# A change to a kernel

A Trainium2 kernel in Tile. Each change is traced through the code before it is run; then its result is given, and at the end why.

## The inputs

From the reference program:

~~~python
D_MODEL = 1024
BATCH = 1
SEQ = 256
DEPTH = 1
N_MIXERS = 3
GRID_W = 64
DEEPNORM_ALPHA = (2 * DEPTH) ** 0.25
DEEPNORM_BETA = (8 * DEPTH) ** -0.25
LN_EPS = 1e-5
GLA_HEADS = 4
GLA_KEY_DIM = D_MODEL // 2
GLA_VAL_DIM = D_MODEL
GLA_HEAD_K = GLA_KEY_DIM // GLA_HEADS
GLA_HEAD_V = GLA_VAL_DIM // GLA_HEADS
GLA_GATE_RANK = 16
GLA_TAU = 16.0
GLA_CHUNK = 64
GLA_NORM_EPS = 1e-6
GLA_IN_WIDTH = 2 * GLA_KEY_DIM + 2 * GLA_VAL_DIM + 2 * GLA_GATE_RANK
HYENA_ORDER = 2
HYENA_POS_EMB = 33
HYENA_FILTER_HIDDEN = 64
HYENA_DECAY_TARGET = 1e-2
HYENA_FAST_DECAY = 0.3
HYENA_SLOW_DECAY = 1.5
HYENA_WINDOW_SHIFT = 0.05
HYENA_FILTER_INIT = 0.05
NA_HEAD_DIM = 32
NA_HEADS = D_MODEL // NA_HEAD_DIM
NA_WIN_ROWS = 8
NA_WIN_COLS = 16
NA_QUERY_COLS = 16
NA_BAND_COLS = NA_WIN_COLS + NA_QUERY_COLS
N_EXPERTS = 32
TOP_K = 4
MOE_D_FF = D_MODEL
SWIGLU_ALPHA = 1.702
SWIGLU_LIMIT = 7.0
N_GLA_LAYERS = len(range(0, DEPTH, N_MIXERS))
N_NA_LAYERS = len(range(2, DEPTH, N_MIXERS))
~~~

The reference program's inputs, by name, type and shape:

~~~text
x: float32 [1, 256, 1024]
ln1_g: float32 [1, 1024]
ln1_b: float32 [1, 1024]
ln2_g: float32 [1, 1024]
ln2_b: float32 [1, 1024]
gla_w_in: float32 [1, 1024, 3104]
gla_gate_w2: float32 [1, 2, 16, 512]
gla_gate_b: float32 [1, 2, 512]
gla_norm_g: float32 [1, 256]
gla_w_out: float32 [1, 1024, 1024]
hy_w_in: float32 [0, 1024, 3072]
hy_b_in: float32 [0, 3072]
hy_conv_w: float32 [0, 3, 3072]
hy_conv_b: float32 [0, 3072]
hy_ffn_w1: float32 [0, 33, 64]
hy_ffn_b1: float32 [0, 64]
hy_sin_freq: float32 [0, 2, 64]
hy_ffn_w2: float32 [0, 64, 64]
hy_ffn_b2: float32 [0, 64]
hy_ffn_w3: float32 [0, 64, 4096]
hy_filt_bias: float32 [0, 2, 1024]
hy_w_out: float32 [0, 1024, 1024]
hy_b_out: float32 [0, 1024]
na_w_in: float32 [0, 1024, 3072]
na_b_in: float32 [0, 3072]
na_rpb: float32 [0, 32, 15, 31]
na_w_out: float32 [0, 1024, 1024]
na_b_out: float32 [0, 1024]
moe_router_w: float32 [1, 1024, 32]
moe_router_b: float32 [1, 32]
moe_w_gu: float32 [1, 32, 1024, 2048]
moe_b_gu: float32 [1, 32, 2048]
moe_w_down: float32 [1, 32, 1024, 1024]
moe_b_down: float32 [1, 32, 1024]
~~~

## The kernel

This version passes the check below.

~~~python
import concourse.bass as bass
import concourse.tile as tile
from concourse import mybir
from concourse._compat import with_exitstack
F32 = mybir.dt.float32
BF = mybir.dt.bfloat16
I32 = mybir.dt.int32
U32 = mybir.dt.uint32
U8 = mybir.dt.uint8
AF = mybir.ActivationFunctionType
OP = mybir.AluOpType
AX = mybir.AxisListType
L, D, P = 256, 1024, 128
H, DK, DV = 4, 128, 256
NE, TOPK, CAP = 32, 4, 64
WIN = 3104
ALPHA = 2.0 ** 0.25
NSLOT = 23
NCH = 12
@with_exitstack
def encoder_kernel(ctx, tc, x, ln1_g, ln1_b, ln2_g, ln2_b, w_in, gate_w2, gate_b, norm_g, w_out,
                   router_w, router_b, w_gu, b_gu, w_down, b_down, out):
    nc = tc.nc
    dve, act, pe, pool, sync = nc.vector, nc.scalar, nc.tensor, nc.gpsimd, nc.sync
    ring = ctx.enter_context(tc.tile_pool(name="ring", bufs=1))
    fixed = ctx.enter_context(tc.tile_pool(name="fixed", bufs=1))
    work = ctx.enter_context(tc.tile_pool(name="work", bufs=2))
    psum = ctx.enter_context(tc.tile_pool(name="psum", bufs=1, space=bass.MemoryType.PSUM))
    dpool = ctx.enter_context(tc.tile_pool(name="dpool", bufs=1, space=bass.MemoryType.DRAM))
    ctx.enter_context(tc.manual_schedule())
    def slot(i, name, shape=(P, 2048), dt=F32):
        return ring.tile(list(shape), dt, name=name, tag=f"s{i}")
    def keep(shape, name, dt=F32, tag=None):
        return fixed.tile(list(shape), dt, name=name, **({"tag": tag} if tag else {}))
    def bank(i, name, shape=(P, 512), dt=F32):
        return psum.tile(list(shape), dt, name=name, tag=f"b{i}")
    def dram(t, off, ap):
        return bass.AP(tensor=t.tensor, offset=t.offset + off, ap=ap)
    def mm(o, l, r, start, stop):
        pe.matmul(o, l, r, start=start, stop=stop, skip_group_check=True)
    def copy(i, o, a):
        if i:
            act.activation(o, a, AF.Copy)
        else:
            dve.tensor_copy(o, a)
    xs = slot(0, "xs", (P, 2, D))
    for t in range(2):
        for c in range(2):
            sync.dma_start(xs[:, t, c * 512:(c + 1) * 512], dram(x, t * P * D + c * 512, [[D, P], [1, 512]]))
    mis = slot(1, "mis")
    wgl = mis[:, 0:256].rearrange("p (k c) -> p k c", k=8)
    rw = mis[:, 256:512].rearrange("p (k c) -> p k c", k=8)
    ngb = mis[:, 768:1024]
    glow = mis[:33, 1024:1280]
    rbb = mis[:, 1536:1568]
    sum10 = mis[:, 1632:1696]
    lnT = mis[:, 1696:1712]
    lnr = mis[:16, 1712:1840]
    sync.dma_start(wgl, dram(w_in, 3072, [[WIN, P], [P * WIN, 8], [1, 32]]))
    wgf = keep((P, 256), "wgf")
    wg = wgf.rearrange("p (k c) -> p k c", k=8)
    gT = wgf[:NE, :]
    c10 = keep((P, 2 * NE), "c10")
    sg = keep((P, 3, D), "sg", tag="xp")
    w2p = sg[:33, 2, :].rearrange("p (d c) -> p d c", d=2)
    pool.memset(w2p, 0.0)
    pool.memset(glow[32:33], 1.0)
    for d in range(2):
        act.dma_start(w2p[d * 16:(d + 1) * 16, d, :], dram(gate_w2, d * 16 * 512, [[512, 16], [1, 512]]))
    act.dma_start(w2p[32:33], dram(gate_b, 0, [[1024, 1], [512, 2], [1, 512]]))
    def load_in(ss, col, name):
        ts = []
        for c in range(4):
            t = slot(ss[c], f"{name}{c}", (P, 2, 1024))
            sync.dma_start(t, dram(w_in, 2 * c * P * WIN + col, [[WIN, P], [P * WIN, 2], [1, 1024]]))
            ts.append(t)
        return ts
    wqk = load_in((2, 3, 4, 5), 0, "wqk")
    sync.dma_start(ngb, dram(norm_g, 0, [[0, P], [1, DV]]))
    sync.dma_start(rw, dram(router_w, 0, [[NE, P], [P * NE, 8], [1, NE]]))
    sync.dma_start(rbb, dram(router_b, 0, [[0, P], [1, NE]]))
    sync.dma_start(lnr[0:8], dram(ln1_g, 0, [[P, 8], [1, P]]))
    sync.dma_start(lnr[8:16], dram(ln1_b, 0, [[P, 8], [1, P]]))
    wv = load_in((6, 7, 8, 9), 1024, "wv")
    bg = slot(22, "bg", (96, 2 * D))
    bp = keep((96, 2 * D), "bp", BF)
    for r in range(3):
        sync.dma_start(bg[r * 32:(r + 1) * 32, :], dram(b_gu, 0, [[2 * D, NE], [1, 2 * D]]))
    ints = slot(19, "ints", (P, 10, P), I32)
    ji, jp, xor = (ints[:, i, :] for i in range(3))
    pool.iota(ji, pattern=[[1, P]], base=0, channel_multiplier=0)
    pool.iota(jp, pattern=[[0, P]], base=0, channel_multiplier=1)
    ident = keep((P, P), "ident")
    dve.tensor_tensor(ident, ji, jp, op=OP.is_equal)
    dve.tensor_tensor(xor, ji, jp, op=OP.bitwise_xor)
    alphai = work.tile([P, P], F32, name="alphai", tag="w")
    dve.tensor_scalar(alphai, ident, ALPHA, None, op0=OP.mult)
    tri = keep((P, P), "tri", BF)
    dve.tensor_tensor(tri, jp, ji, op=OP.is_lt)
    masks = keep((P, 7, P), "masks", U8, tag="wT")
    for i in range(7):
        mk = ints[:, 3 + i, :]
        dve.tensor_scalar(mk, xor, 1 << i, None, op0=OP.bitwise_and)
        pool.tensor_copy(masks[:, i, :], mk)
    ones = keep((P, P), "ones", BF)
    pool.memset(ones, 1.0)
    onesf = keep((P, P), "onesf")
    pool.memset(onesf, 1.0)
    iota32 = keep((P, NE), "iota32")
    pool.iota(iota32, pattern=[[1, NE]], base=0, channel_multiplier=0, allow_small_or_imprecise_dtypes=True)
    slots2 = keep((P, 2, CAP), "slots2")
    pool.iota(slots2, pattern=[[0, 2], [1, CAP]], base=1, channel_multiplier=0,
              allow_small_or_imprecise_dtypes=True)
    sel = keep((96, NE), "sel", BF)
    for r in range(3):
        dve.tensor_copy(sel[r * 32:(r + 1) * 32, :], ident[r * 32:(r + 1) * 32, r * 32:(r + 1) * 32])
    eps = keep((P, 2), "eps")
    pool.memset(eps[:, 0:1], 1e-6)
    pool.memset(eps[:, 1:2], 1e-5)
    dummy = keep((P, 1), "dummy")
    def preload(f):
        act.activation(dummy, eps[:, 0:1], f)
    xT = slot(10, "xT", (P, 8, L))
    n = 0
    for t in range(2):
        for kk in range(2):
            pb = bank(n % 4, "pxT")
            for k in range(4):
                pe.transpose(pb[:, k * P:(k + 1) * P], xs[:, t, (kk * 4 + k) * P:(kk * 4 + k + 1) * P], ident)
            copy(n % 2, xT[:, kk * 4:kk * 4 + 4, t * P:(t + 1) * P], pb.rearrange("p (k t) -> p k t", k=4))
            n += 1
    pg = bank(4, "pglow")
    for k in range(8):
        mm(pg[:32, :L], wgl[:, k, :], xT[:, k, :], k == 0, k == 7)
    dve.tensor_copy(glow[:32], pg[:32, :L])
    A = slot(11, "A", (P, 2, H, L))
    na = slot(12, "na", (P, 4, 512))
    av = A.rearrange("p d (a h) t -> p (d a) (h t)", a=2)
    def gate_logits():
        for i in range(4):
            d, hh = divmod(i, 2)
            pb = bank(i, "plog")
            for h in range(2):
                hd = hh * 2 + h
                mm(pb[:, h * L:(h + 1) * L], w2p[:, d, hd * DK:(hd + 1) * DK], glow, True, True)
            dve.tensor_scalar(av[:, i, :], pb, 0.0, None, op0=OP.min)
            dve.scalar_tensor_tensor(na[:, i, :], av[:, i, :], 2.0, pb, op0=OP.mult, op1=OP.subtract)
        for i in range(4):
            act.activation(na[:, i, :], na[:, i, :], AF.Exp)
        for i in range(4):
            act.activation(na[:, i, :], na[:, i, :], AF.Ln, bias=1.0)
            dve.tensor_sub(av[:, i, :], av[:, i, :], na[:, i, :])
        for i in range(4):
            act.activation(av[:, i, :], av[:, i, :], AF.Exp, scale=1.0 / 16.0)
    QT = slot(13, "QT", (P, 2, H, L))
    KT = slot(14, "KT", (P, 2, H, L))
    KQ = slot(15, "KQ", (P, 2, H, L))
    scale = DK ** -0.5
    gate_logits()
    for h in range(H):
        pb = bank(4 + h, "pqk")
        for j in range(2):
            for k in range(8):
                mm(pb[:, j * L:(j + 1) * L], wqk[k // 2][:, k % 2, j * 512 + h * DK:j * 512 + (h + 1) * DK],
                   xT[:, k, :], k == 0, k == 7)
        act.activation(KQ[:, 1, h, :], pb[:, :L], AF.Copy, scale=scale)
        act.activation(KQ[:, 0, h, :], pb[:, L:], AF.Copy)
        dve.tensor_copy(KT[:, 0, h, :], pb[:, L:])
        pool.tensor_copy(KT[:, 1, h, :], KQ[:, 0, h, :])
        for j, d in ((0, 1), (1, 0)):
            dve.tensor_mul(QT[:, j, h, :], KQ[:, 1, h, :], A[:, d, h, :])
    pool.tensor_copy(bp, bg)
    for r in (1, 2):
        q = slice(r * 32, (r + 1) * 32)
        for _ in range(r):
            pool.tensor_sub(bg[q], bg[q], bp[q])
            pool.tensor_copy(bp[q], bg[q])
    pt = bank(0, "plnT")
    pe.transpose(pt[:, :16], lnr, ident[:16, :16])
    dve.tensor_copy(lnT, pt[:, :16])
    wog = load_in((16, 17, 18, 19), 2048, "wog")
    vv = slot(20, "vv", (P, 2, D))
    jobs = [(wv, True, t, nn) for t in range(2) for nn in range(2)]
    jobs += [(wog, False, t, nn) for t in range(2) for nn in range(2)]
    proj = {"job": 0, "k": 0, "pb": None}
    def proj_step(count=None, until=None):
        while count is None or count > 0:
            if proj["job"] >= len(jobs) or (until is not None and proj["job"] >= until):
                return
            w, isv, t, nn = jobs[proj["job"]]
            k = proj["k"]
            if k == 0:
                proj["pb"] = bank(proj["job"] % 2, "pvo")
            pb = proj["pb"]
            mm(pb, xT[:, k, t * P:(t + 1) * P], w[k // 2][:, k % 2, nn * 512:(nn + 1) * 512], k == 0, k == 7)
            proj["k"] += 1
            if count is not None:
                count -= 1
            if k == 7:
                proj["k"] = 0
                proj["job"] += 1
                cs = slice(nn * 512, (nn + 1) * 512)
                if isv:
                    act.activation(vv[:, t, cs], pb, AF.Copy)
                else:
                    sgs = sg[:, t, cs]
                    act.activation(sgs, pb, AF.Sigmoid)
                    dve.tensor_mul(sgs, sgs, pb)
                    pool.tensor_mul(sgs.rearrange("p (h v) -> p h v", h=2),
                                    sgs.rearrange("p (h v) -> p h v", h=2),
                                    ngb[:, None, :].to_broadcast([P, 2, DV]))
    AT = keep((P, 2, H, 2, P), "AT", tag="sw")
    TT = [A, sg[:, 2, :].rearrange("p (d h m) -> p d h m", d=2, h=H)]
    tts = keep((P, D), "tts", tag="ya")
    off = 0
    for lev in range(2, 8):
        w = 2 * H * (L >> lev)
        TT.append(tts[:, off:off + w].rearrange("p (d h m) -> p d h m", d=2, h=H))
        off += w
    def qview(h, half, b):
        base = QT[:, 0, h, half * P:(half + 1) * P]
        ap = [list(base.ap[0]), [2 * b, P // (2 * b)], [H * L + b, 2]]
        if b > 1:
            ap.append([1, b])
        return bass.AP(tensor=base.tensor, offset=base.offset, ap=ap)
    scb = {}
    def score_level(lev):
        for hh in range(2):
            pb = bank(2 + (2 * (lev + 1) + hh) % 4, "psc")
            scb[lev, hh] = pb
            for h in range(2):
                hd = hh * 2 + h
                for half in range(2):
                    o = pb[:, (h * 2 + half) * P:(h * 2 + half + 1) * P]
                    kk = KQ[:, 0, hd, half * P:(half + 1) * P]
                    mm(o, kk, KQ[:, 1, hd, half * P:(half + 1) * P] if lev < 0 else qview(hd, half, 1 << lev),
                       True, True)
    def score_store(lev):
        for hh in range(2):
            dst = AT[:, 0, hh * 2:hh * 2 + 2].rearrange("p h a t -> p (h a) t")
            src = scb[lev, hh].rearrange("p (a t) -> p a t", a=4)
            if lev < 0:
                dve.tensor_copy(dst, src)
            else:
                dve.copy_predicated(dst, masks[:, lev:lev + 1, :].to_broadcast([P, 4, P]), src)
    def advance(lev):
        b = 1 << lev
        tv = TT[lev].rearrange("p d h (m s) -> p d (h m) s", s=2)
        g = H * L // (2 * b)
        def decay(T, j, s, d):
            v = T[:, j].rearrange("p h (m s r) -> p (h m) s r", s=2, r=b)[:, :, s, :]
            dve.tensor_mul(v, v, tv[:, d, :, 1 - s:2 - s].to_broadcast([P, g, b]))
        for j in range(2):
            decay(KT, j, j, j)
        if lev < 6:
            for j in range(2):
                kv, kc = (T.rearrange("p h (m s r) -> p (h m) s r", s=2, r=2 * b)[:, :, j, :]
                          for T in (KT[:, j], KQ[:, 0]))
                act.activation(kc, kv, AF.Copy)
        decay(QT, 1, 1, 0)
        decay(QT, 0, 0, 1)
        t2 = TT[lev + 1].rearrange("p d h m -> p d (h m)")
        dve.tensor_mul(t2, tv[:, :, :, 0], tv[:, :, :, 1])
        score_store(lev)
    dve.tensor_mul(wg, rw, lnT[:, 0:8][:, :, None].to_broadcast([P, 8, NE]))
    dve.tensor_reduce(sum10[:, :NE], wg.rearrange("p k e -> p e k"), axis=AX.X, op=OP.add)
    dve.tensor_mul(rw, rw, lnT[:, 8:16][:, :, None].to_broadcast([P, 8, NE]))
    dve.tensor_reduce(sum10[:, NE:], rw.rearrange("p k e -> p e k"), axis=AX.X, op=OP.add)
    score_level(-1)
    score_store(-1)
    for lev in range(7):
        score_level(lev)
        advance(lev)
        proj_step(5)
    pt = bank(6, "pc10")
    mm(pt[:, :64], onesf, sum10, True, True)
    dve.tensor_copy(c10, pt[:, :64])
    dve.tensor_add(c10[:, NE:], c10[:, NE:], rbb)
    wo = []
    for c in range(4):
        t = slot(2 + c, f"wo{c}", (P, 4, 512))
        sync.dma_start(t, dram(w_out, (c % 2) * 4 * P * D + (c // 2) * 512, [[D, P], [P * D, 4], [1, 512]]))
        wo.append(t)
    for jt in range(2):
        pb = bank(6 + jt, "poff")
        for h in range(H):
            js, is_ = slice(jt * P, (jt + 1) * P), slice((1 - jt) * P, (2 - jt) * P)
            mm(pb[:, h * P:(h + 1) * P], KT[:, jt, h, js], QT[:, 1 - jt, h, is_], True, True)
        copy(jt, AT[:, 1, :, jt, :], pb.rearrange("p (h t) -> p h t", h=H))
    proj_step(until=6)
    ss = work.tile([P, 2, H], F32, name="ss", bufs=1)
    rstd = work.tile([P, 2, H], F32, name="rstd", bufs=1)
    o2 = slot(13, "o2", (P, 2, D))
    o2T = slot(14, "o2T", (P, 8, L))
    po = {}
    def values(t):
        for hh in range(2):
            pb = po[t, hh] = bank(2 + t * 2 + hh, "po")
            for h in range(2):
                hd = hh * 2 + h
                for jt in range(2):
                    lhs = AT[:, 0, hd, t, :] if jt == t else AT[:, 1, hd, jt, :]
                    mm(pb[:, h * DV:(h + 1) * DV], lhs, vv[:, jt, hd * DV:(hd + 1) * DV], jt == 0, jt == 1)
            for h in range(2):
                hd = hh * 2 + h
                act.activation(o2[:, t, hd * DV:(hd + 1) * DV], pb[:, h * DV:(h + 1) * DV], AF.Square,
                               accum_out=ss[:, t, hd:hd + 1])
        act.activation(rstd[:, t], ss[:, t], AF.Sqrt, scale=1.0 / DV, bias=eps[:, 0:1])
        dve.reciprocal(rstd[:, t], rstd[:, t])
    def gated(t):
        for hd in range(H):
            cs = slice(hd * DV, (hd + 1) * DV)
            dve.scalar_tensor_tensor(o2[:, t, cs], po[t, hd // 2][:, (hd % 2) * DV:(hd % 2 + 1) * DV],
                                     rstd[:, t, hd:hd + 1], sg[:, t, cs], op0=OP.mult, op1=OP.mult)
    def turn_o(t):
        for kk in range(2):
            pb = bank(6 + kk, "poT")
            for k in range(4):
                kb = kk * 4 + k
                pe.transpose(pb[:, k * P:(k + 1) * P], o2[:, t, kb * P:(kb + 1) * P], ident)
            copy(kk, o2T[:, kk * 4:kk * 4 + 4, t * P:(t + 1) * P], pb.rearrange("p (k t) -> p k t", k=4))
    values(0)
    gated(0)
    proj_step(until=7)
    turn_o(0)
    values(1)
    proj_step(until=8)
    gated(1)
    preload(AF.Sqrt)
    zl = keep((P, 2, D), "zl", tag="sw")
    zT = zl[:, 0, :].rearrange("p (k t) -> p k t", k=8)
    ln1 = (zl[:, 1, :], keep((P, D), "ln1b", tag="ya"))
    act.dma_start(ln1[0], dram(ln1_g, 0, [[0, P], [1, D]]))
    act.dma_start(ln1[1], dram(ln1_b, 0, [[0, P], [1, D]]))
    ph = {}
    def out_proj(t, nn, k0=0, k1=8):
        if k0 == 0:
            ph[t, nn] = bank(((0, 1), (2, 3))[t][nn], "ph")
        for k in range(k0, k1):
            mm(ph[t, nn], o2T[:, k, t * P:(t + 1) * P], wo[2 * nn + k // 4][:, k % 4, :], k == 0, k == 7)
    x1 = xs
    xp = keep((P, 2, 3, D), "xp", BF, tag="xp")
    lnst = work.tile([P, 2, 2, 6], F32, name="lnst", bufs=1)
    mv = work.tile([P, 2, 2], F32, name="mv", bufs=1)
    rs = work.tile([P, 2], F32, name="rs", bufs=1)
    posp = keep((P, 2, NE), "posp")
    gate = keep((P, 2, NE), "gate")
    mask = keep((P, 2, NE), "mask", BF)
    eqs = keep((P, 2, TOPK, NE), "eqs", tag="wT")
    dfs = work.tile([P, 2, TOPK], F32, name="dfs", bufs=1)
    exs = work.tile([P, 2, TOPK], F32, name="exs", bufs=1)
    sm = work.tile([P, 2], F32, name="sm", bufs=1)
    pl = {}
    def residual(t, nn):
        cs = slice(nn * 512, (nn + 1) * 512)
        dve.scalar_tensor_tensor(xs[:, t, cs], xs[:, t, cs], ALPHA, ph[t, nn], op0=OP.mult, op1=OP.add)
        dve.bn_stats(lnst[:, t, nn, :], xs[:, t, cs])
    def turn_z(t, nn):
        pb = bank(6 + nn, "pzT")
        for k in range(4):
            kb = nn * 4 + k
            pe.transpose(pb[:, k * P:(k + 1) * P], xs[:, t, kb * P:(kb + 1) * P], ident)
        act.activation(zT[:, nn * 4:nn * 4 + 4, :], pb.rearrange("p (k t) -> p k t", k=4), AF.Copy)
    def stats(t):
        dve.bn_aggr(mv[:, t, :], lnst[:, t])
        act.activation(rs[:, t:t + 1], mv[:, t, 1:2], AF.Sqrt, bias=eps[:, 1:2])
    def inverse(t):
        dve.reciprocal(rs[:, t:t + 1], rs[:, t:t + 1])
    def router(t):
        pl[t] = bank(4 + t, "plg")
        for k in range(8):
            mm(pl[t][:, :NE], zT[:, k, :], wg[:, k, :], k == 0, k == 7)
    def centred(t, nn):
        cs = slice(nn * 512, (nn + 1) * 512)
        dve.scalar_tensor_tensor(x1[:, t, cs], xs[:, t, cs], mv[:, t, 0:1], ln1[0][:, cs],
                                 op0=OP.subtract, op1=OP.mult)
    def normed(t, nn):
        cs = slice(nn * 512, (nn + 1) * 512)
        dve.scalar_tensor_tensor(x1[:, t, cs], x1[:, t, cs], rs[:, t:t + 1], ln1[1][:, cs],
                                 op0=OP.mult, op1=OP.add)
        act.activation(xp[:, t, 0, cs], x1[:, t, cs], AF.Copy)
    def split(t, nn, eng=dve):
        cs = slice(nn * 512, (nn + 1) * 512)
        rest = zT[:, nn * 4:nn * 4 + 4, :].rearrange("p k t -> p (k t)") if t else bank(6 + nn, "prest")
        eng.tensor_sub(rest, x1[:, t, cs], xp[:, t, 0, cs])
        act.activation(xp[:, t, 1, cs], rest, AF.Copy)
        return lambda: eng.tensor_sub(xp[:, t, 2, cs], rest, xp[:, t, 1, cs])
    def top(t):
        lg = work.tile([P, NE], F32, name="lg")
        dve.tensor_scalar(lg, c10[:, :NE], mv[:, t, 0:1], None, op0=OP.mult)
        dve.tensor_sub(lg, pl[t][:, :NE], lg)
        dve.scalar_tensor_tensor(lg, lg, rs[:, t:t + 1], c10[:, NE:], op0=OP.mult, op1=OP.add)
        mx = work.tile([P, 8], F32, name="mx")
        dve.max(mx, lg)
        mi = work.tile([P, 8], U32, name="mi")
        dve.max_index(mi, mx, lg)
        mf = work.tile([P, TOPK], F32, name="mf")
        dve.tensor_copy(mf, mi[:, :TOPK])
        dve.tensor_tensor(eqs[:, t], iota32[:, None, :].to_broadcast([P, TOPK, NE]),
                          mf[:, :, None].to_broadcast([P, TOPK, NE]), op=OP.is_equal)
        with nc.allow_low_precision(reason="0 or 1"):
            dve.tensor_reduce(mask[:, t, :], eqs[:, t].rearrange("p k e -> p e k"), axis=AX.X, op=OP.add)
        pp = bank(4 + t, "ppos")
        if t:
            mm(pp[:, :NE], ones, mask[:, 0, :], True, False)
        mm(pp[:, :NE], tri, mask[:, t, :], t == 0, True)
        def rest():
            dve.scalar_tensor_tensor(posp[:, t, :], pp[:, :NE], 1.0, mask[:, t, :], op0=OP.add, op1=OP.mult)
            dve.tensor_scalar(dfs[:, t], mx[:, :TOPK], mx[:, 0:1], None, op0=OP.subtract)
        return rest
    def gates(t):
        act.activation(exs[:, t], dfs[:, t], AF.Exp, accum_out=sm[:, t:t + 1])
        dve.reciprocal(sm[:, t:t + 1], sm[:, t:t + 1])
        dve.tensor_scalar(exs[:, t], exs[:, t], sm[:, t:t + 1], None, op0=OP.mult)
        dve.tensor_mul(eqs[:, t], eqs[:, t], exs[:, t][:, :, None].to_broadcast([P, TOPK, NE]))
        dve.tensor_reduce(gate[:, t, :], eqs[:, t].rearrange("p k e -> p e k"), axis=AX.X, op=OP.add)
    acc = {}
    def start_acc(t):
        for nn in range(2):
            acc[t * 2 + nn] = bank(t * 2 + nn, "acc")
            mm(acc[t * 2 + nn], alphai, x1[:, t, nn * 512:(nn + 1) * 512], True, False)
    out_proj(0, 0, 0, 6)
    turn_o(1)
    out_proj(0, 0, 6, 8)
    residual(0, 0)
    out_proj(1, 0)
    residual(1, 0)
    out_proj(0, 1, 0, 4)
    turn_z(0, 0)
    out_proj(0, 1, 4, 8)
    residual(0, 1)
    stats(0)
    out_proj(1, 1, 0, 2)
    turn_z(0, 1)
    centred(0, 0)
    centred(0, 1)
    inverse(0)
    out_proj(1, 1, 2, 4)
    normed(0, 0)
    normed(0, 1)
    router(0)
    f0, f1 = split(0, 0), split(0, 1)
    out_proj(1, 1, 4, 6)
    turn_z(1, 0)
    out_proj(1, 1, 6, 8)
    f0()
    f1()
    tail = top(0)
    residual(1, 1)
    start_acc(0)
    turn_z(1, 1)
    stats(1)
    router(1)
    tail()
    centred(1, 0)
    centred(1, 1)
    inverse(1)
    normed(1, 0)
    normed(1, 1)
    f0 = split(1, 0, pool)
    f1 = split(1, 1)
    start_acc(1)
    tail = top(1)
    f0()
    f1()
    tail()
    bdn = keep((NE, D), "bdn")
    act.dma_start(bdn, dram(b_down, 0, [[D, NE], [1, D]]))
    order = [21, 12, 11, 6, 7, 8, 9, 22, 15, 20, 10, 16, 17, 18, 19, 1, 2, 3, 13, 4, 5, 14, 0]
    assert sorted(order) == list(range(NSLOT))
    chunks = {}
    nload = [0]
    def weight(s, name, e, c, last=False):
        if last and c >= 8:
            t = slot(s, name, (P, 4, 512))
            h, j = divmod(c - 8, 2)
            sync.dma_start(t, dram(w_down, e * D * D + j * 4 * P * D + h * 512, [[D, P], [P * D, 4], [1, 512]]))
            return t
        if c < 8:
            t = slot(s, name, (P, 2 * D))
            src = dram(w_gu, 0, [[2 * D, P], [1, 2 * D]])
            o = c * P * 2 * D
            big = D * 2 * D
        else:
            t = slot(s, name, (P, 2, D))
            src = dram(w_down, 0, [[D, P], [P * D, 2], [1, D]])
            o = (c - 8) * 2 * P * D
            big = D * D
        src = bass.AP(tensor=src.tensor, offset=src.offset + o + e * big, ap=[list(a) for a in src.ap])
        sync.dma_start(t, src)
        return t
    def next_slot():
        order.append(order.pop(0))
        return order[-1]
    late = {}
    def load_next():
        i = nload[0]
        if i == NCH * (NE - 5) and "ln2" not in late:
            if "rows" in late:
                late["ln2"] = slot(order.pop(0), "ln2", (P, 2, D))
                return
            late["rows"] = rows = slot(order.pop(0), "rows", (2, D))
            act.dma_start(rows[0:1], dram(ln2_g, 0, [[D, 1], [1, D]]))
            act.dma_start(rows[1:2], dram(ln2_b, 0, [[D, 1], [1, D]]))
        elif i < NCH * NE:
            chunks[i] = weight(next_slot(), f"w{i}", i // NCH, i % NCH, i // NCH == NE - 1)
            nload[0] += 1
    sw = keep((P, 4, 512), "sw", tag="sw")
    xg = sw[:, 3, :].rearrange("p (k s) -> p k s", k=8)
    ya = keep((P, 2, 512), "ya", tag="ya")
    y, aT = ya[:, 0, :], ya[:, 1, :]
    wT = keep((P, L), "wT", tag="wT")
    turn = [0]
    def misc(name):
        turn[0] ^= 1
        return bank(6 + turn[0], name)
    def gather(pcol, outer=False):
        oh = work.tile([P, 2, CAP], BF, name="oh")
        for t in range(2):
            dve.tensor_scalar(oh[:, t, :], slots2[:, 0, :], pcol(t), None, op0=OP.is_equal)
        pb = misc("pxg")
        parts = [(k, i) for k in range(8) for i in range(6)]
        if outer:
            parts = [(k, i) for i in range(6) for k in range(8)]
        for k, i in parts:
            mm(pb[:, k * CAP:(k + 1) * CAP], xp[:, i // 3, i % 3, k * P:(k + 1) * P], oh[:, i // 3, :],
               i == 0 and (k == 0 or not outer), i == 5)
        return lambda: act.activation(sw[:, 3, :], pb, AF.Copy)
    def combine_w(pcol, gcol):
        pb = misc("pW")
        for t in range(2):
            w = work.tile([P, 2, CAP], F32, name="w", tag="w")
            dve.tensor_scalar(w, slots2, pcol(t), gcol(t), op0=OP.is_equal, op1=OP.mult)
            pe.transpose(pb[:, t * P:(t + 1) * P], w.rearrange("p a s -> p (a s)"), ident)
        return lambda: act.activation(wT, pb[:, :L], AF.Copy)
    def first_product(chunk, bias, after=None, between=None):
        pgl = [bank(4 + i, f"pgu{i}") for i in range(2)]
        for c in range(4):
            bias(pgl[c // 2][(c % 2) * 64:(c % 2) * 64 + 64, :], c)
        for k in range(8):
            w = chunk(k)
            for c in range(4):
                mm(pgl[c // 2][(c % 2) * 64:(c % 2) * 64 + 64, :], xg[:, k, :], w[:, c * 512:(c + 1) * 512],
                   False, k == 7)
            if after:
                after()
            if between:
                between(k)
        return pgl
    def swiglu(pgl, fill):
        g, s, l = (sw[:, i, :] for i in range(3))
        dve.tensor_scalar(g, pgl[0], 7.0, None, op0=OP.min)
        act.activation(s, g, AF.Sigmoid, scale=1.702)
        dve.tensor_scalar(l, pgl[1], 7.0, -7.0, op0=OP.min, op1=OP.max)
        dve.scalar_tensor_tensor(l, l, 1.0, g, op0=OP.add, op1=OP.mult)
        for f in fill:
            f()
        pb = misc("paT")
        for c in range(4):
            if c % 2 == 0:
                cs = slice(c * P, (c + 2) * P)
                dve.tensor_mul(s[:, cs], l[:, cs], s[:, cs])
            pe.transpose(pb[:, c * P:(c + 1) * P], s[:, c * P:(c + 1) * P], ident)
        act.activation(aT, pb, AF.Copy)
    def second_product(chunk, after=None):
        py = misc("py")
        for c in range(4):
            w = chunk(8 + c)
            for j in range(2):
                kk = 2 * c + j
                a0 = (kk % 4) * P + (kk // 4) * CAP
                for h in range(2):
                    mm(py[h * 64:(h + 1) * 64, :], aT[:, a0:a0 + CAP], w[:, j, h * 512:(h + 1) * 512],
                       kk == 0, kk == 7)
            if after:
                after()
        act.activation(y, py, AF.Copy)
    def last_product(chunk, after):
        ys = (y, sw[:, 3, :])
        for h in range(2):
            py = misc("py")
            for c in range(2):
                w = chunk(8 + 2 * h + c)
                for j in range(4):
                    a0 = j * P + c * CAP
                    mm(py[(j % 2) * 64:(j % 2) * 64 + 64, :], aT[:, a0:a0 + CAP], w[:, j, :],
                       c == 0 and j < 2, c == 1 and j > 1)
            act.activation(ys[h], py, AF.Copy)
        for h in range(2):
            for t in range(2):
                mm(acc[t * 2 + h], wT[:, t * P:(t + 1) * P], ys[h], False, True)
            after(h)
    def scatter(last=False):
        for t in range(2):
            for h in range(2):
                mm(acc[t * 2 + h], wT[h * 64:(h + 1) * 64, t * P:(t + 1) * P], y[h * 64:(h + 1) * 64, :], False, last)
    def pcol(e):
        return lambda t: posp[:, t, e:e + 1]
    def gcol(e):
        return lambda t: gate[:, t, e:e + 1]
    for _ in range(NSLOT):
        load_next()
    gather(pcol(0), True)()
    gates(0)
    gates(1)
    preload(AF.Sigmoid)
    cnt = keep((1, 8), "cnt", I32)
    def overflow():
        hold = order[:3]
        many = nc.values_load(cnt[0:1, 0:1], min_val=0, max_val=L)
        with tc.If(many > CAP):
            cols = dpool.tile([2, 2, P, NE], F32, name="cols")
            for j, src in ((0, posp), (1, gate)):
                for t in range(2):
                    sync.dma_start(cols[j, t], src[:, t, :])
            with tc.For_i(0, NE, 1) as e:
                pg = work.tile([P, 2, 2], F32, name="pg", bufs=1)
                row = slot(hold[2], "row", (1, 2 * D))
                with nc.allow_non_contiguous_dma(reason="a column"):
                    for j in range(2):
                        for t in range(2):
                            base = cols[j, t]
                            sync.dma_start(pg[:, j, t:t + 1],
                                           bass.AP(tensor=base.tensor, offset=base.offset + e, ap=[[NE, P], [1, 1]]))
                sync.dma_start(row, bass.AP(tensor=b_gu.tensor, offset=b_gu.offset + e * (2 * D),
                                            ap=[[2 * D, 1], [1, 2 * D]]))
                for r in range(1, L // CAP):
                    dve.tensor_scalar(pg[:, 0, :], pg[:, 0, :], float(CAP), None, op0=OP.subtract)
                    p_, g_ = (lambda t: pg[:, 0, t:t + 1]), (lambda t: pg[:, 1, t:t + 1])
                    gather(p_)()
                    combine_w(p_, g_)()
                    def chunk(c):
                        return weight(hold[c % 2], f"o{r}_{c}", e, c)
                    pgl = first_product(chunk, lambda o, c: mm(o, onesf[0:1, :CAP], row[:, c * 512:(c + 1) * 512],
                                                               True, False))
                    swiglu(pgl, [])
                    second_product(chunk)
                    scatter()
    e_over = 16
    pending = False
    for e in range(NE):
        fill = []
        end = e == NE - 1
        def early(k):
            if k == 3:
                scatter()
            if k == 4:
                combine_w(pcol(e), gcol(e))()
        pgl = first_product(lambda c: chunks[NCH * e + c],
                            lambda o, c: mm(o, sel[:, e:e + 1].to_broadcast([96, CAP]),
                                            bp[:, c * 512:(c + 1) * 512], True, False), load_next,
                            early if end else None)
        if end:
            swiglu(pgl, [])
            break
        if pending:
            scatter()
        if e == 0:
            for t in range(2):
                pt = bank(7, "pgT")
                pe.transpose(pt[:NE, :P], gate[:, t, :], ident)
                act.activation(gT[:, t * P:(t + 1) * P], pt[:NE, :P], AF.Copy)
            pc = bank(7, "pcnt")
            for t in range(2):
                mm(pc[:1, :NE], ones[:, :1], mask[:, t, :], t == 0, t == 1)
            cmax = keep((1, 8), "cmax")
            dve.max(cmax, pc[:1, :NE])
            dve.tensor_copy(cnt, cmax)
        if e == 1:
            for t in range(2):
                for nn in range(2):
                    mm(acc[t * 2 + nn], gT[:, t * P:(t + 1) * P], bdn[:, nn * 512:(nn + 1) * 512], False, False)
        fill.append(combine_w(pcol(e), gcol(e)))
        if e != e_over:
            fill.append(gather(pcol(e + 1)))
        swiglu(pgl, fill)
        if e == e_over:
            second_product(lambda c: chunks[NCH * e + c])
            load_next()
            scatter()
            overflow()
            for _ in range(3):
                load_next()
            gather(pcol(e + 1))()
        else:
            second_product(lambda c: chunks[NCH * e + c], load_next)
        pending = e != e_over
        if e == NE - 3:
            rows, ln2 = late["rows"], late["ln2"]
            for j in range(2):
                for c in range(2):
                    pb = misc("pln2")
                    mm(pb, ident[0:2, j:j + 1].to_broadcast([2, P]), rows[:, c * 512:(c + 1) * 512], True, True)
                    act.activation(ln2[:, j, c * 512:(c + 1) * 512], pb, AF.Copy)
    preload(AF.Sqrt)
    st2 = work.tile([P, 2, 2, 6], F32, name="st2", bufs=1)
    mv2 = work.tile([P, 2, 2], F32, name="mv2", bufs=1)
    rs2 = work.tile([P, 2], F32, name="rs2", bufs=1)
    nb2 = work.tile([P, 1], F32, name="nb2", bufs=1)
    z = slot(next_slot(), "z", (P, 2, D))
    halves = [slice(0, 512), slice(512, 1024)]
    def stats2(h):
        for t in range(2):
            dve.bn_stats(st2[:, t, h, :], acc[t * 2 + h])
            if h:
                dve.bn_aggr(mv2[:, t, :], st2[:, t])
                act.activation(rs2[:, t:t + 1], mv2[:, t, 1:2], AF.Sqrt, bias=eps[:, 1:2])
    def store(t, a, b):
        sync.dma_start(dram(out, t * P * D + a, [[D, P], [1, b - a]]), z[:, t, a:b])
    def spread(t, h):
        dve.scalar_tensor_tensor(z[:, t, halves[h]], acc[t * 2 + h], mv2[:, t, 0:1], ln2[:, 0, halves[h]],
                                 op0=OP.subtract, op1=OP.mult)
    def shift(t, h):
        dve.scalar_tensor_tensor(z[:, t, halves[h]], z[:, t, halves[h]], rs2[:, t:t + 1], ln2[:, 1, halves[h]],
                                 op0=OP.mult, op1=OP.add)
    last_product(lambda c: chunks[NCH * (NE - 1) + c], stats2)
    dve.reciprocal(rs2[:, 1:2], rs2[:, 1:2])
    dve.scalar_tensor_tensor(nb2, mv2[:, 1, 0:1], -1.0, rs2[:, 1:2], op0=OP.mult, op1=OP.mult)
    zh = z[:, 1, halves[1]]
    act.activation(zh, acc[3], AF.Identity, scale=rs2[:, 1:2], bias=nb2)
    pool.tensor_mul(zh, zh, ln2[:, 0, halves[1]])
    pool.tensor_add(zh, zh, ln2[:, 1, halves[1]])
    dve.reciprocal(rs2[:, 0:1], rs2[:, 0:1])
    spread(0, 0)
    spread(0, 1)
    shift(0, 0)
    shift(0, 1)
    store(0, 0, D)
    spread(1, 0)
    shift(1, 0)
    store(1, 0, 512)
    store(1, 512, D)
_INS = ['x', 'ln1_g', 'ln1_b', 'ln2_g', 'ln2_b', 'gla_w_in', 'gla_gate_w2', 'gla_gate_b', 'gla_norm_g',
        'gla_w_out', 'moe_router_w', 'moe_router_b', 'moe_w_gu', 'moe_b_gu', 'moe_w_down', 'moe_b_down']
_OUT = (1, L, D)
def kernel(**inputs):
    import numpy as _np
    import concourse.bacc as _bacc
    from concourse.bass_utils import run_bass_kernel_spmd as _run
    nc = _bacc.Bacc("TRN2", target_bir_lowering=False, num_devices=1, dynamic_dma_scratch_size=64)
    arrays, args = {}, []
    for name in _INS:
        a = _np.ascontiguousarray(inputs[name])
        arrays[f"in_{name}_dram"] = a
        args.append(nc.dram_tensor(f"in_{name}_dram", a.shape, mybir.dt.from_np(a.dtype), kind="ExternalInput").ap())
    args.append(nc.dram_tensor("out_0_dram", _OUT, F32, kind="ExternalOutput").ap())
    with tile.TileContext(nc) as tc:
        encoder_kernel(tc, *args)
    r = _run(nc, [arrays], core_ids=[0])
    return r.results[0]["out_0_dram"]
~~~

## The check

Each version is built for the chip and then run in the instruction-level simulator with its race detector on. The run must end, and the outputs must be finite and agree with the reference within bounds. A version can fail by a data race, a semaphore race, a deadlock, NaN or inf, wrong values, a read of memory that it has not written, or a refusal by the build. The simulator fills memory that was never written with NaN and refuses most reads of bytes that still belong to an earlier tile. Tile gives a tile its slot at its first write; tiles of one tag take their slots in the order in which the code first writes them, while other ready work may be reordered; a deadlock over slots is found when the kernel is built.

## Change 1, to the kernel above

~~~diff
--- before.py
+++ after.py
@@ -4,6 +4,7 @@
 from concourse._compat import with_exitstack
 F32 = mybir.dt.float32
 BF = mybir.dt.bfloat16
+F32R = mybir.dt.float32r
 I32 = mybir.dt.int32
 U32 = mybir.dt.uint32
 U8 = mybir.dt.uint8
@@ -38,11 +39,61 @@
         return bass.AP(tensor=t.tensor, offset=t.offset + off, ap=ap)
     def mm(o, l, r, start, stop):
         pe.matmul(o, l, r, start=start, stop=stop, skip_group_check=True)
+    def mm3(o, lh, ll, rh, rl, start, stop):
+        mm(o, lh, rh, start, False)
+        mm(o, lh, rl, False, False)
+        mm(o, ll, rh, False, stop)
+    def cleave(src, hi, lo, eng):
+        act.activation(hi, src, AF.Copy)
+        eng.tensor_sub(lo, src, hi.bitcast(F32))
+    def cleave_w(src, sh, sl, name, eng):
+        hi, lo = (slot(i, name + p, (P, 2, 1024), F32R) for i, p in ((sh, "h"), (sl, "l")))
+        cleave(src, hi, lo, eng)
+        return hi, lo
     def copy(i, o, a):
         if i:
             act.activation(o, a, AF.Copy)
         else:
             dve.tensor_copy(o, a)
+    order = [11, 9, 18, 19, 5, 21, 2, 10, 22, 1, 20, 13, 3, 8, 16, 7, 17, 6, 12, 4, 14, 15, 0]
+    assert sorted(order) == list(range(NSLOT))
+    chunks = {}
+    nload = [0]
+    def weight(s, name, e, c, last=False):
+        if last and c >= 8:
+            t = slot(s, name, (P, 4, 512))
+            h, j = divmod(c - 8, 2)
+            sync.dma_start(t, dram(w_down, e * D * D + j * 4 * P * D + h * 512, [[D, P], [P * D, 4], [1, 512]]))
+            return t
+        if c < 8:
+            t = slot(s, name, (P, 2 * D))
+            src = dram(w_gu, 0, [[2 * D, P], [1, 2 * D]])
+            o = c * P * 2 * D
+            big = D * 2 * D
+        else:
+            t = slot(s, name, (P, 2, D))
+            src = dram(w_down, 0, [[D, P], [P * D, 2], [1, D]])
+            o = (c - 8) * 2 * P * D
+            big = D * D
+        src = bass.AP(tensor=src.tensor, offset=src.offset + o + e * big, ap=[list(a) for a in src.ap])
+        sync.dma_start(t, src)
+        return t
+    def next_slot():
+        order.append(order.pop(0))
+        return order[-1]
+    late = {}
+    def load_next():
+        i = nload[0]
+        if i == NCH * (NE - 5) and "ln2" not in late:
+            if "rows" in late:
+                late["ln2"] = slot(order.pop(0), "ln2", (P, 2, D))
+                return
+            late["rows"] = rows = slot(order.pop(0), "rows", (2, D))
+            act.dma_start(rows[0:1], dram(ln2_g, 0, [[D, 1], [1, D]]))
+            act.dma_start(rows[1:2], dram(ln2_b, 0, [[D, 1], [1, D]]))
+        elif i < NCH * NE:
+            chunks[i] = weight(next_slot(), f"w{i}", i // NCH, i % NCH, i // NCH == NE - 1)
+            nload[0] += 1
     xs = slot(0, "xs", (P, 2, D))
     for t in range(2):
         for c in range(2):
@@ -82,10 +133,6 @@
     sync.dma_start(lnr[0:8], dram(ln1_g, 0, [[P, 8], [1, P]]))
     sync.dma_start(lnr[8:16], dram(ln1_b, 0, [[P, 8], [1, P]]))
     wv = load_in((6, 7, 8, 9), 1024, "wv")
-    bg = slot(22, "bg", (96, 2 * D))
-    bp = keep((96, 2 * D), "bp", BF)
-    for r in range(3):
-        sync.dma_start(bg[r * 32:(r + 1) * 32, :], dram(b_gu, 0, [[2 * D, NE], [1, 2 * D]]))
     ints = slot(19, "ints", (P, 10, P), I32)
     ji, jp, xor = (ints[:, i, :] for i in range(3))
     pool.iota(ji, pattern=[[1, P]], base=0, channel_multiplier=0)
@@ -120,19 +167,25 @@
     dummy = keep((P, 1), "dummy")
     def preload(f):
         act.activation(dummy, eps[:, 0:1], f)
-    xT = slot(10, "xT", (P, 8, L))
+    wgs = slot(21, "wgs", (P, 2, 8, 32), F32R)
+    wgs = (wgs[:, 0], wgs[:, 1])
+    xT = (slot(10, "xTh", (P, 8, L), F32R), slot(22, "xTl", (P, 8, L), F32R))
     n = 0
     for t in range(2):
         for kk in range(2):
             pb = bank(n % 4, "pxT")
             for k in range(4):
                 pe.transpose(pb[:, k * P:(k + 1) * P], xs[:, t, (kk * 4 + k) * P:(kk * 4 + k + 1) * P], ident)
-            copy(n % 2, xT[:, kk * 4:kk * 4 + 4, t * P:(t + 1) * P], pb.rearrange("p (k t) -> p k t", k=4))
+            hi, lo = (v[:, kk * 4:kk * 4 + 4, t * P:(t + 1) * P] for v in xT)
+            cleave(pb.rearrange("p (k t) -> p k t", k=4), hi, lo, dve)
             n += 1
+            if n == 1:
+                cleave(wgl, wgs[0], wgs[1], pool)
     pg = bank(4, "pglow")
     for k in range(8):
-        mm(pg[:32, :L], wgl[:, k, :], xT[:, k, :], k == 0, k == 7)
+        mm3(pg[:32, :L], wgs[0][:, k, :], wgs[1][:, k, :], xT[0][:, k, :], xT[1][:, k, :], k == 0, k == 7)
     dve.tensor_copy(glow[:32], pg[:32, :L])
+    wqk[0] = cleave_w(wqk[0], 16, 19, "wqk0", pool)
     A = slot(11, "A", (P, 2, H, L))
     na = slot(12, "na", (P, 4, 512))
     av = A.rearrange("p d (a h) t -> p (d a) (h t)", a=2)
@@ -145,8 +198,10 @@
                 mm(pb[:, h * L:(h + 1) * L], w2p[:, d, hd * DK:(hd + 1) * DK], glow, True, True)
             dve.tensor_scalar(av[:, i, :], pb, 0.0, None, op0=OP.min)
             dve.scalar_tensor_tensor(na[:, i, :], av[:, i, :], 2.0, pb, op0=OP.mult, op1=OP.subtract)
+        wqk[1] = cleave_w(wqk[1], 17, 2, "wqk1", dve)
         for i in range(4):
             act.activation(na[:, i, :], na[:, i, :], AF.Exp)
+        wqk[2] = cleave_w(wqk[2], 18, 3, "wqk2", dve)
         for i in range(4):
             act.activation(na[:, i, :], na[:, i, :], AF.Ln, bias=1.0)
             dve.tensor_sub(av[:, i, :], av[:, i, :], na[:, i, :])
@@ -157,49 +212,70 @@
     KQ = slot(15, "KQ", (P, 2, H, L))
     scale = DK ** -0.5
     gate_logits()
+    wqk[3] = cleave_w(wqk[3], 20, 4, "wqk3", dve)
+    pqk = [bank(4 + h, "pqk") for h in range(H)]
+    for c in range(4):
+        hi, lo = wqk[c]
+        for h in range(H):
+            for j in range(2):
+                cs = slice(j * 512 + h * DK, j * 512 + (h + 1) * DK)
+                for kk in range(2):
+                    k = 2 * c + kk
+                    mm3(pqk[h][:, j * L:(j + 1) * L], hi[:, kk, cs], lo[:, kk, cs], xT[0][:, k, :], xT[1][:, k, :],
+                        j == 0 and k == 0, k == 7)
+        if c == 1:
+            pt = bank(0, "plnT")
+            pe.transpose(pt[:, :16], lnr, ident[:16, :16])
+            dve.tensor_copy(lnT, pt[:, :16])
+            dve.tensor_mul(wg, rw, lnT[:, 0:8][:, :, None].to_broadcast([P, 8, NE]))
+            dve.tensor_reduce(sum10[:, :NE], wg.rearrange("p k e -> p e k"), axis=AX.X, op=OP.add)
+            dve.tensor_mul(rw, rw, lnT[:, 8:16][:, :, None].to_broadcast([P, 8, NE]))
+            dve.tensor_reduce(sum10[:, NE:], rw.rearrange("p k e -> p e k"), axis=AX.X, op=OP.add)
+        if c == 2:
+            pt = bank(1, "pc10")
+            mm(pt[:, :64], onesf, sum10, True, True)
+            dve.tensor_copy(c10, pt[:, :64])
+            dve.tensor_add(c10[:, NE:], c10[:, NE:], rbb)
+    wv[0] = cleave_w(wv[0], 16, 5, "wv0", dve)
     for h in range(H):
-        pb = bank(4 + h, "pqk")
-        for j in range(2):
-            for k in range(8):
-                mm(pb[:, j * L:(j + 1) * L], wqk[k // 2][:, k % 2, j * 512 + h * DK:j * 512 + (h + 1) * DK],
-                   xT[:, k, :], k == 0, k == 7)
+        pb = pqk[h]
         act.activation(KQ[:, 1, h, :], pb[:, :L], AF.Copy, scale=scale)
         act.activation(KQ[:, 0, h, :], pb[:, L:], AF.Copy)
         dve.tensor_copy(KT[:, 0, h, :], pb[:, L:])
         pool.tensor_copy(KT[:, 1, h, :], KQ[:, 0, h, :])
         for j, d in ((0, 1), (1, 0)):
             dve.tensor_mul(QT[:, j, h, :], KQ[:, 1, h, :], A[:, d, h, :])
-    pool.tensor_copy(bp, bg)
-    for r in (1, 2):
-        q = slice(r * 32, (r + 1) * 32)
-        for _ in range(r):
-            pool.tensor_sub(bg[q], bg[q], bp[q])
-            pool.tensor_copy(bp[q], bg[q])
-    pt = bank(0, "plnT")
-    pe.transpose(pt[:, :16], lnr, ident[:16, :16])
-    dve.tensor_copy(lnT, pt[:, :16])
-    wog = load_in((16, 17, 18, 19), 2048, "wog")
+    wv[1] = cleave_w(wv[1], 17, 6, "wv1", dve)
+    wog = load_in((19, 21, 2, 12), 2048, "wog")
+    bg = slot(4, "bg", (96, 2 * D))
+    bp = keep((96, 2 * D), "bp", BF)
+    for r in range(3):
+        sync.dma_start(bg[r * 32:(r + 1) * 32, :], dram(b_gu, 0, [[2 * D, NE], [1, 2 * D]]))
+    def bias_part(i):
+        if i == 0:
+            act.activation(bp, bg, AF.Copy)
+        else:
+            r = max(1, i - 1)
+            q = slice(r * 32, (r + 1) * 32)
+            for q in ([slice(32, 64), slice(64, 96)] if i == 1 else [slice(64, 96)]):
+                pool.tensor_sub(bg[q], bg[q], bp[q])
+                act.activation(bp[q], bg[q], AF.Copy)
     vv = slot(20, "vv", (P, 2, D))
-    jobs = [(wv, True, t, nn) for t in range(2) for nn in range(2)]
-    jobs += [(wog, False, t, nn) for t in range(2) for nn in range(2)]
-    proj = {"job": 0, "k": 0, "pb": None}
-    def proj_step(count=None, until=None):
-        while count is None or count > 0:
-            if proj["job"] >= len(jobs) or (until is not None and proj["job"] >= until):
-                return
-            w, isv, t, nn = jobs[proj["job"]]
-            k = proj["k"]
-            if k == 0:
-                proj["pb"] = bank(proj["job"] % 2, "pvo")
-            pb = proj["pb"]
-            mm(pb, xT[:, k, t * P:(t + 1) * P], w[k // 2][:, k % 2, nn * 512:(nn + 1) * 512], k == 0, k == 7)
-            proj["k"] += 1
-            if count is not None:
-                count -= 1
-            if k == 7:
-                proj["k"] = 0
-                proj["job"] += 1
-                cs = slice(nn * 512, (nn + 1) * 512)
+    vob = (0, 1, 6, 7)
+    pvo = {}
+    def proj(w, c, isv):
+        hi, lo = w
+        for i in range(4):
+            t, nn = divmod(i, 2)
+            cs = slice(nn * 512, (nn + 1) * 512)
+            if c == 0:
+                pvo[i] = bank(vob[i], "pvo")
+            for kk in range(2):
+                k = 2 * c + kk
+                mm3(pvo[i], xT[0][:, k, t * P:(t + 1) * P], xT[1][:, k, t * P:(t + 1) * P],
+                    hi[:, kk, cs], lo[:, kk, cs], k == 0, k == 7)
+            if c == 3:
+                pb = pvo[i]
                 if isv:
                     act.activation(vv[:, t, cs], pb, AF.Copy)
                 else:
@@ -262,40 +338,69 @@
         t2 = TT[lev + 1].rearrange("p d h m -> p d (h m)")
         dve.tensor_mul(t2, tv[:, :, :, 0], tv[:, :, :, 1])
         score_store(lev)
-    dve.tensor_mul(wg, rw, lnT[:, 0:8][:, :, None].to_broadcast([P, 8, NE]))
-    dve.tensor_reduce(sum10[:, :NE], wg.rearrange("p k e -> p e k"), axis=AX.X, op=OP.add)
-    dve.tensor_mul(rw, rw, lnT[:, 8:16][:, :, None].to_broadcast([P, 8, NE]))
-    dve.tensor_reduce(sum10[:, NE:], rw.rearrange("p k e -> p e k"), axis=AX.X, op=OP.add)
+    wo = []
+    def load_wo(s):
+        c = len(wo)
+        t = slot(s, f"wo{c}", (P, 4, 512))
+        sync.dma_start(t, dram(w_out, (c % 2) * 4 * P * D + (c // 2) * 512, [[D, P], [P * D, 4], [1, 512]]))
+        wo.append(t)
+    def cleave_wo(c, sh, sl):
+        hi, lo = (slot(i, f"wo{p}{c}", (P, 4, 512), F32R) for i, p in ((sh, "h"), (sl, "l")))
+        cleave(wo[c], hi, lo, pool)
+        wo[c] = (hi, lo)
     score_level(-1)
     score_store(-1)
     for lev in range(7):
         score_level(lev)
         advance(lev)
-        proj_step(5)
-    pt = bank(6, "pc10")
-    mm(pt[:, :64], onesf, sum10, True, True)
-    dve.tensor_copy(c10, pt[:, :64])
-    dve.tensor_add(c10[:, NE:], c10[:, NE:], rbb)
-    wo = []
-    for c in range(4):
-        t = slot(2 + c, f"wo{c}", (P, 4, 512))
-        sync.dma_start(t, dram(w_out, (c % 2) * 4 * P * D + (c // 2) * 512, [[D, P], [P * D, 4], [1, 512]]))
-        wo.append(t)
+        if lev == 0:
+            load_next()
+        if lev < 2:
+            wv[lev + 2] = cleave_w(wv[lev + 2], *((18, 7), (3, 8))[lev], f"wv{lev + 2}", dve)
+        elif lev < 6:
+            wog[lev - 2] = cleave_w(wog[lev - 2], *((16, 5), (17, 6), (18, 19), (21, 2))[lev - 2], f"wog{lev - 2}",
+                                    dve)
+        if lev < 3:
+            bias_part(lev)
+        if lev < 4:
+            proj(wv[lev], lev, True)
+        else:
+            proj(wog[lev - 4], lev - 4, False)
+        if lev == 1:
+            load_next()
+        elif lev == 2:
+            load_wo(7)
+            load_wo(4)
+        elif lev == 3:
+            cleave_wo(0, 3, 8)
+        elif lev == 4:
+            cleave_wo(1, 16, 7)
+            load_wo(4)
+            load_wo(5)
+        elif lev == 5:
+            cleave_wo(2, 17, 6)
+        elif lev == 6:
+            load_next()
+            load_next()
+            cleave_wo(3, 12, 4)
+            load_next()
     for jt in range(2):
-        pb = bank(6 + jt, "poff")
+        pb = bank(2 + jt, "poff")
         for h in range(H):
             js, is_ = slice(jt * P, (jt + 1) * P), slice((1 - jt) * P, (2 - jt) * P)
             mm(pb[:, h * P:(h + 1) * P], KT[:, jt, h, js], QT[:, 1 - jt, h, is_], True, True)
         copy(jt, AT[:, 1, :, jt, :], pb.rearrange("p (h t) -> p h t", h=H))
-    proj_step(until=6)
+    proj(wog[3], 3, False)
+    for _ in range(4):
+        load_next()
     ss = work.tile([P, 2, H], F32, name="ss", bufs=1)
     rstd = work.tile([P, 2, H], F32, name="rstd", bufs=1)
     o2 = slot(13, "o2", (P, 2, D))
-    o2T = slot(14, "o2T", (P, 8, L))
+    o2T = (slot(14, "o2Th", (P, 8, L), F32R), slot(15, "o2Tl", (P, 8, L), F32R))
     po = {}
     def values(t):
         for hh in range(2):
-            pb = po[t, hh] = bank(2 + t * 2 + hh, "po")
+            pb = po[t, hh] = bank(4 - t * 2 + hh, "po")
             for h in range(2):
                 hd = hh * 2 + h
                 for jt in range(2):
@@ -318,13 +423,12 @@
             for k in range(4):
                 kb = kk * 4 + k
                 pe.transpose(pb[:, k * P:(k + 1) * P], o2[:, t, kb * P:(kb + 1) * P], ident)
-            copy(kk, o2T[:, kk * 4:kk * 4 + 4, t * P:(t + 1) * P], pb.rearrange("p (k t) -> p k t", k=4))
+            hi, lo = (v[:, kk * 4:kk * 4 + 4, t * P:(t + 1) * P] for v in o2T)
+            cleave(pb.rearrange("p (k t) -> p k t", k=4), hi, lo, dve)
     values(0)
     gated(0)
-    proj_step(until=7)
+    values(1)
     turn_o(0)
-    values(1)
-    proj_step(until=8)
     gated(1)
     preload(AF.Sqrt)
     zl = keep((P, 2, D), "zl", tag="sw")
@@ -337,7 +441,8 @@
         if k0 == 0:
             ph[t, nn] = bank(((0, 1), (2, 3))[t][nn], "ph")
         for k in range(k0, k1):
-            mm(ph[t, nn], o2T[:, k, t * P:(t + 1) * P], wo[2 * nn + k // 4][:, k % 4, :], k == 0, k == 7)
+            hi, lo = (v[:, k % 4, :] for v in wo[2 * nn + k // 4])
+            mm3(ph[t, nn], o2T[0][:, k, t * P:(t + 1) * P], o2T[1][:, k, t * P:(t + 1) * P], hi, lo, k == 0, k == 7)
     x1 = xs
     xp = keep((P, 2, 3, D), "xp", BF, tag="xp")
     lnst = work.tile([P, 2, 2, 6], F32, name="lnst", bufs=1)
@@ -466,45 +571,6 @@
     tail()
     bdn = keep((NE, D), "bdn")
     act.dma_start(bdn, dram(b_down, 0, [[D, NE], [1, D]]))
-    order = [21, 12, 11, 6, 7, 8, 9, 22, 15, 20, 10, 16, 17, 18, 19, 1, 2, 3, 13, 4, 5, 14, 0]
-    assert sorted(order) == list(range(NSLOT))
-    chunks = {}
-    nload = [0]
-    def weight(s, name, e, c, last=False):
-        if last and c >= 8:
-            t = slot(s, name, (P, 4, 512))
-            h, j = divmod(c - 8, 2)
-            sync.dma_start(t, dram(w_down, e * D * D + j * 4 * P * D + h * 512, [[D, P], [P * D, 4], [1, 512]]))
-            return t
-        if c < 8:
-            t = slot(s, name, (P, 2 * D))
-            src = dram(w_gu, 0, [[2 * D, P], [1, 2 * D]])
-            o = c * P * 2 * D
-            big = D * 2 * D
-        else:
-            t = slot(s, name, (P, 2, D))
-            src = dram(w_down, 0, [[D, P], [P * D, 2], [1, D]])
-            o = (c - 8) * 2 * P * D
-            big = D * D
-        src = bass.AP(tensor=src.tensor, offset=src.offset + o + e * big, ap=[list(a) for a in src.ap])
-        sync.dma_start(t, src)
-        return t
-    def next_slot():
-        order.append(order.pop(0))
-        return order[-1]
-    late = {}
-    def load_next():
-        i = nload[0]
-        if i == NCH * (NE - 5) and "ln2" not in late:
-            if "rows" in late:
-                late["ln2"] = slot(order.pop(0), "ln2", (P, 2, D))
-                return
-            late["rows"] = rows = slot(order.pop(0), "rows", (2, D))
-            act.dma_start(rows[0:1], dram(ln2_g, 0, [[D, 1], [1, D]]))
-            act.dma_start(rows[1:2], dram(ln2_b, 0, [[D, 1], [1, D]]))
-        elif i < NCH * NE:
-            chunks[i] = weight(next_slot(), f"w{i}", i // NCH, i % NCH, i // NCH == NE - 1)
-            nload[0] += 1
     sw = keep((P, 4, 512), "sw", tag="sw")
     xg = sw[:, 3, :].rearrange("p (k s) -> p k s", k=8)
     ya = keep((P, 2, 512), "ya", tag="ya")
@@ -598,7 +664,7 @@
         return lambda t: posp[:, t, e:e + 1]
     def gcol(e):
         return lambda t: gate[:, t, e:e + 1]
-    for _ in range(NSLOT):
+    while nload[0] < NSLOT:
         load_next()
     gather(pcol(0), True)()
     gates(0)
~~~

### Trace

1. The hunks in order.
 - `F32R` alias.
 - `mm3`, `cleave`, `cleave_w`; the weight loader (`order`, `weight`, `load_next`) moves up with a new `order`.
 - `bg` leaves slot 22.
 - `wgs` in slot 21; `xT` becomes a pair in slots 10 and 22; `pglow` uses `mm3`.
 - `wqk` is split into slots 16/19, 17/2, 18/3, 20/4; `pqk` holds banks 4 to 7 at once; `plnT` and `pc10` take banks 0 and 1.
 - `wv[0]`, `wv[1]` are split; `wog` goes to 19, 21, 2, 12; `bg` to 4; `proj_step` becomes `proj` with banks 0, 1, 6, 7.
 - The level loop gains loads and splits; `poff` moves to banks 2 and 3.
 - `o2T` becomes a pair in 14 and 15; `po` banks change; `out_proj` uses `mm3`.
 - The old loader goes; the final fill is `while nload[0] < NSLOT`.

2. Operands. Are the pieces legal? In `cleave`, ACT writes `hi` as float32r, then `eng.tensor_sub(lo, src, hi.bitcast(F32))`. With a PSUM source (`pxT`, `poT`) the engine is `dve`, with one PSUM input. The `pool` calls take `wgl`, `wqk[0]` and `wo[c]`, all SBUF, so the rule that GpSimd cannot touch PSUM holds. The subtraction depends on `hi`, so ACT and VectorE reads of one bank follow one another through that dependency. Every `mm3` operand pair is float32r on both sides. Every output stays within 512 fp32 columns: 256 for `pglow` and `pqk`, 512 elsewhere.

3. Values. `mm3` sums hi·hi, hi·lo and lo·hi; only lo·lo is dropped. If writing float32r rounds, the dropped term is second order in the rounding step. The Trainium skill does not give the width of float32r, so the numeric margin is not shown exactly. `lo` is formed from the stored `hi`, so whatever the write rounded off is carried into it.

4. Accumulation flags. `pqk[h]` holds two column ranges in one bank. The start is `j == 0 and k == 0`, so at c=0, j=0, kk=0 the first matmul clears the bank's bits. At j=1, k=0 the start is False and columns 256 to 511 have clear bits. The Trainium skill's PSUM page says such a matmul overwrites, and names this idiom: `first_mm` only on the first matmul issued in the bank × quadrant, with disjoint columns. Trips c=1, 2 add and c=3, kk=1 stops. A `j`-independent start at k=0 would have wiped the first half; the condition avoids it. `pvo[i]` has one group per bank, so k==0 suffices there.

5. Early slots. Does any new tile come in code before the last reader of the old one?
 - Slot 19: `ints` ends with the mask copies, then `wqk0l`.
 - Slot 2: raw `wqk[0]` is cleaved before `wqk1l` takes slot 2; raw `wqk[1]` (3) is cleaved before `wqk2l`; raw `wqk[2]` (4) before `wqk3l`.
 - Slot 5: raw `wqk[3]` is cleaved before `wv0l`; slot 16's `wqk0h` is last read in the qk loop, before `wv0h`.
 - Slot 6: raw `wv[0]` is cleaved before `wv1l`; slot 20's `wqk3h` ends before `vv`.
 - `wog` loads into 19, 21, 2, 12: `wqk0l`, `wgs`, `wqk1l`, `na` are all past their last use. `bg` in 4 follows `wqk3l`.

6. The level loop by hand.
 - lev 0: `load_next` takes slot 11 after `advance(0)`, the last user of `A` as `TT[0]`. `wv2` splits to 18/7; slot 7's raw `wv[1]` is already cleaved. `proj(wv[0],0)` runs.
 - lev 1: `wv3` splits to 3/8 after raw `wv[2]` in 8 was cleaved; the load then takes slot 9, whose raw `wv[3]` was just cleaved.
 - lev 2: `wog0` goes to 16/5, whose `wv0` pair ended in lev 0. `bias_part(2)` is the last reader of `bg`; `proj(wv[2],2)` ends `wv2l`. Only then come `load_wo(7)` and `load_wo(4)`.
 - lev 3: `wog1` goes to 17/6, whose `wv1` ended in lev 1; after `proj(wv[3],3)`, `cleave_wo(0,3,8)`.
 - lev 4: `wog2` to 18/19, with `wv2h` and raw `wog[0]` finished; after `proj(wog[0],0)`, `cleave_wo(1,16,7)`, then slots 4 and 5 reload: raw `wo[1]` and `wog0l` are done.
 - lev 5: `wog3` to 21/2, with raw `wog[1]` and `wog[2]` cleaved; after `proj(wog[1],1)`, `cleave_wo(2,17,6)`.
 - lev 6: `proj(wog[2],2)` frees 18 and 19 for two loads; `cleave_wo(3,12,4)` uses finished raw `wog[3]` and raw `wo[2]`; then slot 5, raw `wo[3]`, is loaded.
 No wait points forward in code, so no cycle over slots appears.

7. Remaining loads. After `proj(wog[3],3)` four loads take 21, 2, 10, 22: `wog3` and both `xT` pieces have had their last read. That makes nine loads (11, 9, 18, 19, 5, 21, 2, 10, 22). The `while` adds fourteen: 1, 20, 13, 3, 8, 16, 7, 17, 6, 12, 4, 14, 15, 0. They stand after every `out_proj`, `values` and `start_acc(1)`, so `mis`, `vv`, `wo`, `o2T` and `x1` are finished. After 23 rotations `order` is back at its start.

8. Does the new order upset `overflow`? At e=16, `nload` is 23+192+9=224; `hold` names the slots of chunks 201 to 203. Consumption has reached 204, so they are dead; the counting does not depend on which numbers the list holds.

9. PSUM banks. Score banks are 2+(2(lev+1)+hh)%4, always 2 to 5, while `pvo` keeps 0, 1, 6, 7 open. Lev 6 uses 4 and 5; lev 5 used 2 and 3 and was stored, so `poff` at 2, 3 follows. `po` takes 4, 5 for t=0 and 2, 3 for t=1. `turn_o` uses 6, 7 after the sigmoid products. `out_proj(1,0)` takes bank 2 only after `gated(1)`. `plg` takes 4 after `gated(0)`.

10. Moved producers. `lnT`, `wg`, `sum10`, `c10` are now made inside the qk loop. Does PE wait on itself? `pc10` at c=2 waits for VectorE sums, which wait for `plnT` at c=1, earlier on PE; VectorE's `wqk[3]` split stands before them and needs only DMA, ACT and slot 4, freed by the `wqk[2]` split. It closes. `router` reads `wg` much later.

11. Bias splitting. The old code ran partitions 32:64 once and 64:96 twice. `bias_part(1)` does both, `bias_part(2)` does 64:96 again: the same counts. The unused first `q` and `r` have no effect. `bp` is complete at lev 2.

12. Space. The largest new tile, `(P, 8, L)` or `(P, 2, 1024)` at 4 bytes, is 8 KiB, the existing slot size; no tag is added.

13. Weighing. No fault was found. The riskiest access is `load_wo(4)` at lev 2 over `bg`, closed by `if lev < 3: bias_part(lev)` standing above it. What remains open is float32r rounding against the bound, and builder rules for float32r not printed. The forecast is a pass.

Verdict before the run: it passes the check (chance of passing: 77 in 100).

### Result

The version passed the check.

## Why change 1 passed

A near version deadlocked:

~~~text
DeadlockException: Deadlock detected!
Tile wgs_149 (needed by I-160, InstTensorTensor from kernel.py::48) is waiting for a slot of tag 's21' of pool 'ring' (bufs=1); all of that tag's slots are held by wgs_148.
If the tiles on a line above must be live at the same time, raise bufs= for their tag or give some of them another tag.
  line 812, in kernel: with tile.TileContext(nc) as tc:
~~~

From that version to this one:

~~~diff
--- before.py
+++ after.py
@@ -168,5 +168,6 @@
     def preload(f):
         act.activation(dummy, eps[:, 0:1], f)
-    wgs = [slot(21, "wgs", (P, 2, 8, 32), F32R)[:, i] for i in range(2)]
+    wgs = slot(21, "wgs", (P, 2, 8, 32), F32R)
+    wgs = (wgs[:, 0], wgs[:, 1])
     xT = (slot(10, "xTh", (P, 8, L), F32R), slot(22, "xTl", (P, 8, L), F32R))
     n = 0
~~~

The place where the near version broke is `wgs`, two operands sharing the one-buffer tag `s21`. `wgs = slot(21, "wgs", (P, 2, 8, 32), F32R)` makes one tile, and `wgs = (wgs[:, 0], wgs[:, 1])` takes two views of it, so `cleave(wgl, wgs[0], wgs[1], pool)` needs one slot.

In the near version the list comprehension called `slot(21, ...)` once per `i`: two tiles, `wgs_148` and `wgs_149`, with bufs=1. The message has I-160, an InstTensorTensor, wanting `s21` for `wgs_149` while `wgs_148` holds it. Counted through the diff, line 48 is `eng.tensor_sub(lo, src, hi.bitcast(F32))` in `cleave`: it writes the low half and reads the high half, so the tile that holds the slot cannot be released before it runs. The `pglow` products also need both halves live. The message shows the limit of one live tile per tag at bufs=1; Tile releases a tile only after all of its accessors, and the code shows that these come after the wait.

The other slot reuses followed in steps 5, 6 and 7 each place the old tile's last reader before the new tile's first write, for example `bias_part(lev)` before `load_wo(4)`.

The trace in hindsight. The forecast was right. Steps 5, 6 and 7 decided it by following the slots, and steps 4 and 9 cover the PSUM banks. Recounted: nine early loads and fourteen later ones make 23; 23+192+9=224; score banks stay in 2 to 5. Step 13's ranking passed over the place where the near version broke: step 5 only notes `wgs` as past its last use and never asks how many tiles `slot(21, ...)` makes. The doubts left open in steps 3 and 13, float32r rounding against the bound and builder rules for float32r, rested on unprinted facts; the simulator and build settle them for this check, not for the chip.

To carry over. When a tensor is split into high and low parts under a one-buffer tag, count the calls that make tiles, not the names: two live parts must be views of one tile or sit in different tags, or `bufs=` must be raised for their tag.
